# A change to a kernel

A Trainium2 kernel in raw Bass. Each change is traced through the code before it is run; then its result is given, and at the end why.

## The inputs

From the reference program:

~~~python
D_MODEL = 1024
BATCH = 1
SEQ = 1024
DEPTH = 1
DEC_BATCH = 8
DEC_SEQ = 8
PAST_LEN = 256
PAGE_SIZE = 128
CONV_WIDTH = D_MODEL // 2
SB_HEADS = 8
SB_HEAD_DIM = 64
SB_WIDTH = SB_HEADS * SB_HEAD_DIM
KSIZE = 3
D_FF = 2816
PLE_DIM = 256
Q_BLOCK = 128
EPS = 1e-6
SB_BIAS_INIT = -6.0
IN_SIZES = [CONV_WIDTH] * 3 + [SB_WIDTH] * 3 + [D_MODEL] * 2
N_IN = sum(IN_SIZES)
IN_SPLITS = np.cumsum(IN_SIZES)[:-1].tolist()
kernel_name = "gated_shortconv_stickbreaking_convffn_decode_step"
_drawn_inputs = setup_inputs
def setup_inputs(seed: int = 0) -> dict:
    key = jax.random.key(seed)
    ks = iter(jax.random.split(key, 40))
    f32 = jnp.float32
    n_pages = PAST_LEN // PAGE_SIZE
    n_used = DEC_BATCH * n_pages
    n_pool = n_used + n_used // 4
    def nrm(shape, scale=1.0):
        return jax.random.normal(next(ks), shape, f32) * scale
    def gain(shape):
        return 1.0 + 0.05 * jax.random.normal(next(ks), shape, f32)
    x_prompt = nrm((BATCH, SEQ, D_MODEL))
    x_sample = nrm((DEC_BATCH, DEC_SEQ, D_MODEL))
    cache_k = nrm((DEPTH, n_pool, PAGE_SIZE, SB_HEADS, SB_HEAD_DIM))
    cache_v = nrm((DEPTH, n_pool, PAGE_SIZE, SB_HEADS, SB_HEAD_DIM))
    state_conv = nrm((DEPTH, DEC_BATCH, KSIZE - 1, CONV_WIDTH))
    state_ffn_conv = nrm((DEPTH, DEC_BATCH, KSIZE - 1, 2 * D_FF))
    page_table = jax.random.permutation(next(ks), n_pool)[:n_used].reshape(DEC_BATCH, n_pages).astype(jnp.int32)
    p_prompt = nrm((DEPTH, BATCH, SEQ, PLE_DIM))
    p_sample = nrm((DEPTH, DEC_BATCH, DEC_SEQ, PLE_DIM))
    return {
        "x_prompt": x_prompt, "x_sample": x_sample,
        "cache_k": cache_k, "cache_v": cache_v,
        "state_conv": state_conv, "state_ffn_conv": state_ffn_conv,
        "page_table": page_table, "p_prompt": p_prompt, "p_sample": p_sample,
        "g_pre_mix": gain((DEPTH, D_MODEL)),
        "w_in": nrm((DEPTH, D_MODEL, N_IN), D_MODEL ** -0.5),
        "w_conv_a": nrm((DEPTH, KSIZE, CONV_WIDTH), KSIZE ** -0.5),
        "w_a": nrm((DEPTH, CONV_WIDTH, D_MODEL), CONV_WIDTH ** -0.5),
        "w_b": nrm((DEPTH, SB_WIDTH, D_MODEL), SB_WIDTH ** -0.5),
        "sb_bias": SB_BIAS_INIT + nrm((DEPTH, SB_HEADS), 0.1),
        "w_o": nrm((DEPTH, D_MODEL, D_MODEL), D_MODEL ** -0.5),
        "g_post_mix": gain((DEPTH, D_MODEL)),
        "g_pre_ffn": gain((DEPTH, D_MODEL)),
        "w_up": nrm((DEPTH, D_MODEL, 2 * D_FF), D_MODEL ** -0.5),
        "w_conv_f": nrm((DEPTH, KSIZE, 2 * D_FF), KSIZE ** -0.5),
        "b_conv_f": nrm((DEPTH, 2 * D_FF), 0.01),
        "w_down": nrm((DEPTH, D_FF, D_MODEL), D_FF ** -0.5),
        "g_post_ffn": gain((DEPTH, D_MODEL)),
        "w_ple": nrm((DEPTH, PLE_DIM, D_MODEL), PLE_DIM ** -0.5),
        "g_ple_gate": gain((DEPTH, D_MODEL)),
        "w_ple_gate": nrm((DEPTH, D_MODEL, D_MODEL), D_MODEL ** -0.5),
        "g_post_ple": gain((DEPTH, D_MODEL)),
    }
def setup_inputs(seed=0):
    import zlib
    import numpy as np
    out = dict(_drawn_inputs(seed))
    spreads = {}
    factors = {'sb_bias': 8.0, 'b_conv_f': 7.739, 'g_ple_gate': 5.719}
    for name, (base, spread) in spreads.items():
        noise = np.random.default_rng([zlib.crc32(name.encode()), seed]).standard_normal(out[name].shape)
        drawn = base * np.exp(spread * noise) if base else spread * noise
        out[name] = __import__('jax').numpy.asarray(drawn.astype(out[name].dtype))
    for name, factor in factors.items():
        out[name] = (out[name] * factor).astype(out[name].dtype)
    return out
~~~

## The kernel

This version passes the check below. Parts that the changes do not touch are left out, as marked.

~~~python
from contextlib import ExitStack, contextmanager
import concourse.bass as bass
from concourse import mybir
F32 = mybir.dt.float32
F32R = mybir.dt.float32r
I32 = mybir.dt.int32
ALU = mybir.AluOpType
ACT = mybir.ActivationFunctionType
ds = bass.ds
P = 128
D = 1024
KD = D // P
SEQ = 1024
NB, NT = 8, 8
NS = NB * NT
TOK = SEQ + NS
GROUPS = [(0, 384), (384, 384), (768, 320)]
NG = 3
BLK = SEQ // P
CW = 512
NC4 = CW // P
# ... lines 22 to 24 left out
PAGES = 2
EPS = 1e-6
SCALE = 64 ** -0.5
BIG = 1.0e30
FAR = -BIG / SCALE
# ... lines 30 to 54 stand in the diff
    for units in ([3] * 40 + [6] * 8 + [3] * 8 + [(27, 3)] + [3] * 3 + [3, 3, 12, 12, 3, 3] * 10 + [12] * 2
                  + [(6, 12), (3, 12)] + [3] * 8):
        gap, k = units if isinstance(units, tuple) else (0, units)
        n += gap + k
        ends.append(n)
    return ends
ENDS = job_ends()
LAST_UP = NC4 * 10 + 8 + 8 + 4 + 60 - 1
WIDE0, WIDE1 = ENDS[NC4 * 10 + 16] - 3, ENDS[LAST_UP + 2]
XHI1 = 2 * NC4 + KD * NG
XHI2 = XHI1 + KD * NG + NFF + 2 * NG
class Count:
    def __init__(self):
        self.base, self.turn = 0, None
    def at(self, d=0):
        v = self.base + d
        return v if self.turn is None else v + self.turn
    def step(self, k=1):
        self.base += k
        return self.at()
@contextmanager
def loop(eng, n, adds):
    with eng.Fori(0, n) as it:
        before = {c: c.base for c in adds}
        for c, per in adds.items():
            c.turn = it * per
        yield it
        for c, per in adds.items():
            assert c.base - before[c] == per, (list(adds.values()), [x.base - before[x] for x in adds])
            c.turn = None
    for c, per in adds.items():
        c.base = before[c] + n * per
def build(nc, inp, out, gate_spill):
    with ExitStack() as ctx:
        def sem(name):
            return ctx.enter_context(nc.semaphore(name))
        BASE = 16512
        TOP = 229368
        def at(name, shape, offset, dt=F32):
            size = 4
            for x in shape[1:]:
                size *= x
            assert BASE + offset + size <= TOP, (name, offset + size)
            return nc.alloc_sbuf_tensor_at(name, shape, dt, offset=BASE + offset)
# ... lines 99 to 101 left out
            def take(self, name, shape, dt=F32):
                size = 4
                for x in shape[1:]:
                    size *= x
                t = at(name, shape, self.p, dt)
                self.p += (size + 31) // 32 * 32
                assert self.p <= self.end, (name, self.p, self.end)
                return t
# ... lines 110 to 115 left out
        ch, cl, oh, ol = (a.take(n, [P, NC4, TOK], F32R) for n in ("ch", "cl", "oh", "ol"))
        y = at("y", [P, KD, TOK], R1)
        xn2 = at("xn2", [P, BLK, D], R1 + ACTS)
        a = Region(R1 + ACTS, R2)
        fh, fl = a.take("fh", [P, 2, TOK], F32R), a.take("fl", [P, 2, TOK], F32R)
        pn = at("pn", [P, BLK + 1, PLE], R2 - 9 * PLE * 4)
        ple = at("ple", [P, KD, TOK], R1 + ACTS)
        on = at("on", [P, 2, 3, D], R1 + ACTS)
        xn = at("xn", [P, BLK + 1, D], R2)
        cout = at("cout", [P, NC4, TOK], R2)
        oT = at("oT", [P, NC4, TOK], R2 + NC4 * TOK * 4)
# ... lines 127 to 134 left out
        ident = a.take("ident", [P, P])
# ... lines 136 to 139 left out
        farb = a.take("farb", [P, 2, P])
        fars = a.take("fars", [P, 384])
        bfars = a.take("bfars", [P, 384])
        gains = a.take("gains", [P, 6 * KD])
        bias = a.take("bias", [P, 8])
        bias2 = a.take("bias2", [P, 8])
        qbd = a.take("qbd", [P, NB, 2, NT])
# ... lines 147 to 153 left out
        xn2s = a.take("xn2s", [NS, D])
        trif, compf = a.take("trif", [P, P]), a.take("compf", [P, P])
        gnat = a.take("gnat", [6 * KD, P])
        brow = a.take("brow", [1, 8])
        a = Region(R2 + ACTS, R3)
        qh, kh = a.take("qh", [P, TOK], F32R), a.take("kh", [P, TOK], F32R)
        qf, kf = at("qf", [P, TOK], a.p), at("kf", [P, TOK], a.p + TOK * 4)
        ql, kl = a.take("ql", [P, TOK], F32R), a.take("kl", [P, TOK], F32R)
# ... lines 162 to 173 stand in the diff
        lh = [a2.take(f"lh{i}", [P, 512], F32R) for i in range(2)]
        aa = [a2.take(f"aa{i}", [P, 512]) for i in range(2)]
        cwr = a2.take("cwr", [2 * NB + 3, P])
        so = a2.take("so", [P, 18])
        sot = a2.take("sot", [2 * NB, 2, P])
        cwt = a2.take("cwt", [P, 19])
        pgt = a2.take("pgt", [1, NB * PAGES], I32)
        ks = a2.take("ks", [P, NS])
# ... lines 182 to 198 left out
        banks = [nc.alloc_psum_tensor(f"bank{i}", [P, 512], F32) for i in range(8)]
# ... lines 200 to 202 left out
        sb_ = banks[3:5]
        pb_ = banks[5:7]
        mb_ = banks[6:8]
        ob_ = banks[7]
# ... lines 207 to 218 left out
        so_out = sem("so_out")
# ... lines 220 to 230 left out
        a_m = sem("a_m")
        a_abs, a_exp, a_ln, a_lhi, a_a = (sem(n) for n in ("a_abs", "a_exp", "a_ln", "a_lhi", "a_a"))
# ... lines 233 to 235 left out
        a_xhi = sem("a_xhi")
# ... lines 237 to 245 left out
        d_qbd = sem("d_qbd")
        d_qk = sem("d_qk")
        d_z, d_sp, d_llo, d_sub = (sem(n) for n in ("d_z", "d_sp", "d_llo", "d_sub"))
        d_so = sem("d_so")
# ... lines 250 to 252 left out
        d_mrg = sem("d_mrg")
        d_cg = sem("d_cg")
        d_act = sem("d_act")
        d_e = sem("d_e")
        sp_held, pe_held = sem("sp_held"), sem("pe_held")
# ... lines 258 to 263 stand in the diff
        ck = inp["cache_k"].rearrange("l n p h d -> (l n) p (h d)")
        cvv = inp["cache_v"].rearrange("l n p h d -> (l n) p (h d)")
        NPOOL = ck.shape[0]
        w_in = inp["w_in"].rearrange("l (k p) n -> p (l k) n", p=P)
        w_a = inp["w_a"].rearrange("l (k p) n -> p (l k) n", p=P)
# ... lines 269 to 284 left out
        cp_o = out["conv_prompt"].rearrange("l n t c -> (l n t) c")
        cs_o = out["conv_sample"].rearrange("l b t c -> (l b t) c")
        fp_o = out["ffn_conv_prompt"].rearrange("l n t c -> (l n t) c")
        fs_o = out["ffn_conv_sample"].rearrange("l b t c -> (l b t) c")
        IN_COLS = [(3 * CW, P), (4 * CW, P), (5 * CW, P), (CW, P), (2 * CW, P), (0, P),
                   (6 * CW, 2 * P), (6 * CW + P, 2 * P), (6 * CW + D, 2 * P), (6 * CW + D + P, 2 * P)]
        NIN = len(IN_COLS)
        NJOBS = NIN * NC4 + 8 + 8 + 4 + 60 + 2 + 2 + 8
        def block_rows(b):
            return P if b < BLK else NS
# ... lines 295 to 309 left out
        def _(sp):
# ... lines 311 to 334 left out
            for g in range(NG):
                bs = [b for b in group_blocks(g) if b < BLK]
                sp.dma_start(xn[:, bs[0]:bs[-1] + 1, :], xp[:, bs[0]:bs[-1] + 1, :]).then_inc(x_in[g], 16)
                if g == NG - 1:
                    sp.dma_start(xn[0:NS, BLK, :], xsm).then_inc(x_in[g], 16)
# ... lines 340 to 349 left out
            def rows_in(c):
                sp.dma_start(cwr[0:2 * NB, :], st_c[:, ds(c * P, P)]).then_inc(cwr_in, 16)
                sp.dma_start(cwr[2 * NB:2 * NB + 3, :], wc[:, ds(c * P, P)]).then_inc(cwr_in, 16)
            def cached(c, q, dst, src, done):
                for i in range(4):
# ... lines 355 to 357 left out
                    sp.dma_start(dst(q, i), src[ds(page, 1), :, ds(c * P, P)].rearrange("o p d -> p (o d)")).then_inc(done, 16)
            def keys(c, q):
                cached(c, q, lambda q, i: pk[:, q % 2, i, :], ck, pk_in[q % 2])
            def values(c, q):
                cached(c, q, lambda q, i: pv[:, 4 * q + i, :], cvv, pv_in)
# ... lines 363 to 419 left out
            def gates(m, s):
                for h in range(2):
                    sp.dma_start(gat[2 * s + h][:, :], gate_spill[ds(h * KD + m, 1), :, :].rearrange("o p t -> p (o t)")).then_inc(gat_in[s], 16)
# ... lines 423 to 467 left out
            sp.dma_start(pn[:, 0:BLK, :], pp).then_inc(p_in, 16)
            sp.dma_start(pn[0:NS, BLK, :], psm).then_inc(p_in, 16)
# ... lines 470 to 483 left out
        def _(pool):
# ... lines 485 to 503 left out
            g.memset(qbd[:, :, :, :], 0.0).then_inc(g_const, 1)
# ... lines 505 to 532 left out
            pool.wait_ge(a_m, 1)
# ... lines 534 to 613 left out
        def _(act):
            s_ = nc.scalar
            me = Count()
            job, unit, sqn, mis, rtn = Count(), Count(), Count(), Count(), Count()
# ... lines 618 to 623 left out
            fld = Count()
# ... lines 625 to 629 left out
            def whi():
# ... lines 631 to 634 left out
                s_.activation(wh[s][:, :], raw[s][:, :], ACT.Copy).then_inc(a_hi, 1)
                job.step()
            pmn = Count()
            def evac(ops, done=None, b=None):
                b = mb_[mis.base % 2] if b is None else b
                mis.step()
                if done is None:
                    act.wait_ge(p_m, pmn.step())
                else:
                    act.wait_ge(p_av, done)
                for i, (dst, src) in enumerate(ops(b)):
                    ins = s_.activation(dst, src, ACT.Copy)
                ins.then_inc(a_m, 1)
            def square(src, gr):
# ... lines 649 to 652 left out
                s_.activation(sq[k % 2][:, 0:GROUPS[gr][1]], src, ACT.Square).then_inc(a_sq, 1)
            def square_summed(src, gr, i):
# ... lines 655 to 660 left out
                s_.activation(sq[k % 2][:, 0:GROUPS[gr][1]], src, ACT.Square).then_inc(a_sq, 1)
            def rsqrt(summed=False):
                for gr in range(NG):
# ... lines 664 to 667 left out
                    then(s_.activation(part(rt[:, :], gr), part(ms[:, :], gr), ACT.Ln))
                    s_.activation(part(rt[:, :], gr), part(rt[:, :], gr), ACT.Exp, scale=-0.5).then_inc(a_rt, 1)
            def tables(name):
                s_.preload_act_table_set(name)
            tables("natural_log_exp_and_others")
            for gr in range(NG):
                for k in range(KD):
                    act.wait_ge(p_unit, unit.step())
                    b = ub[(unit.base - 1) % 3][:, 0:GROUPS[gr][1]]
                    s_.activation(part(xh[:, k, :], gr), b, ACT.Copy)
                    square_summed(b, gr, gr * KD + k)
                if gr == 0:
                    evac(lambda b: [(gains[:, :], b[:, 0:6 * KD])])
                    evac(lambda b: [(bias[:, :], b[:, 0:8])])
# ... lines 682 to 685 left out
            stn = [Count() for _ in range(NG)]
            for g in range(NG):
                act.sem_inc(stg_out[g], 16)
                stn[g].base = 16
            vno, soo, att = Count(), Count(), Count()
            def pair(c):
                def rounded(hi, src, u):
                    for g in range(NG):
                        act.wait_ge(d_unit, punit.at(u + g + 1))
# ... lines 695 to 705 stand in the diff
                    if kind == 0:
                        act.wait_ge(stg_out[g], stn[g].at())
                        dst = stg[g][:, :].rearrange("p (b n) -> p b n", n=P)
                    else:
                        dst = vn[:, 3 * g:3 * g + 3, :]
                    def ops(b):
# ... lines 712 to 714 left out
                        return [(dst[:, 0:2, :], b[:, 0:2, :]), (dst[0:NS, 2, :], b[0:NS, 2, :])]
                    evac(ops, b=ob_)
                    act.wait_ge(a_m, mis.at())
                    o, os_, sm = (kp_o, ks_o, stg_out[g]) if kind == 0 else (vp_o, vs_o, vn_out)
                    nb = 3 if g < 2 else 2
                    act.dma_start(o[:, 3 * g:3 * g + nb, ds(c * P, P)], dst[:, 0:nb, :]).then_inc(sm, 16)
                    if g == 2:
                        act.dma_start(os_[:, ds(c * P, P)], dst[0:NS, 2, :]).then_inc(sm, 16)
                    if kind == 0:
                        stn[g].step(16 if g < 2 else 32)
# ... lines 725 to 727 left out
                for g in range(NG):
                    stn[g].step(64)
                for n in range(SLOTS):
                    if n >= 1 and n - 1 < NSTEP:
                        s = n - 1
                        w = step_shape(s)[1]
                        act.wait_ge(d_sp, att.at(s + 1))
                        if s - 2 in COMPS:
                            act.wait_ge(p_comp, cmp.at(COMPS.index(s - 2) + 1))
                        elif s >= 2:
                            act.wait_ge(p_tri, att.at(s - 1))
                        s_.activation(lh[s % 2][:, 0:w], tt[s % 3][:, 0:w], ACT.Copy).then_inc(a_lhi, 1)
                    if n >= 2 and n - 2 < NSTEP:
# ... lines 741 to 749 stand in the diff
                            act.wait_ge(p_comp, cmp.at(COMPS.index(n - 3) + 1))
                        elif n >= 3:
                            act.wait_ge(p_tri, att.at(n - 2))
                        w = step_shape(n)[1]
                        t = tt[n % 3][:, 0:w]
                        s_.activation(t, z[n % 3][:, 0:w], ACT.Abs).then_inc(a_abs, 1)
                        act.wait_ge(a_abs, att.at(n + 1))
                        s_.activation(t, t, ACT.Exp, scale=-1.0).then_inc(a_exp, 1)
                        act.wait_ge(a_exp, att.at(n + 1))
                        s_.activation(t, t, ACT.Ln, bias=1.0).then_inc(a_ln, 1)
                    if FILL_AT.get(n, 1) % 3 == 0:
                        whi()
# ... lines 762 to 799 stand in the diff
            act.wait_ge(p_unit, ENDS[39])
            act.wait_ge(d_unit, ENDS[39])
            for src, dst in ((cout, ch), (oT, oh)):
                for k in range(NC4):
                    s_.activation(dst[:, k, :], src[:, k, :], ACT.Copy).then_inc(a_xhi, 1)
                    xhn.step()
            gn = [Count(), Count()]
            mrg = Count()
            tables("sigmoid_and_others")
            def merge(s):
                act.wait_ge(gat_in[s], gn[s].step(32))
                for h in range(2):
                    s_.activation(gat[2 * s + h][:, :], gat[2 * s + h][:, :], ACT.Sigmoid).then_inc(a_sig, 1)
            def merge_hi(m):
                for gr in range(NG):
                    act.wait_ge(d_x, mrg.step())
                    s_.activation(part(bh[:, ds(m, 1), :].rearrange("p o t -> p (o t)"), gr), ma[gr][:, 0:GROUPS[gr][1]],
# ... lines 817 to 819 left out
            with loop(act, 4, {fld: 12, job: 2, mrg: 6, xhn: 6, gn[0]: 32, gn[1]: 32}) as t:
# ... lines 821 to 824 left out
                fld.step(12)
            unit.base += 48
            def squares(m):
                for gr in range(NG):
                    act.wait_ge(d_unit, unit.step())
                    square(part(y[:, ds(m, 1), :].rearrange("p o t -> p (o t)"), gr), gr)
# ... lines 831 to 834 left out
            with loop(act, 4, {fld: 6, job: 2, unit: 6, sqn: 6, gsn: 6}) as t:
# ... lines 836 to 838 left out
                fld.step(6)
# ... lines 840 to 842 left out
            def update(done, n):
                for gr in range(NG):
                    for k in range(KD):
                        act.wait_ge(done, n.step())
                        s_.activation(part(bh[:, k, :], gr), part(y[:, k, :], gr), ACT.Copy).then_inc(a_xhi, 1)
# ... lines 848 to 853 left out
            def rows(pr):
                evac(lambda b: [(fw[pr][:, :, :], b[:, 0:40].rearrange("p (h n) -> p h n", h=2))])
            def gelu():
                act.wait_ge(d_cg, cgn.step())
                s_.activation(cg[:, :], cg[:, :], ACT.Gelu_apprx_tanh).then_inc(a_gelu, 1)
            def act_hi(k):
                act.wait_ge(d_act, acn.step())
                s_.activation(fh[:, k, :], cg[:, :], ACT.Copy).then_inc(a_xhi, 1)
                xhn.step()
            def states(t):
                act.wait_ge(so_out, soo.at())
                evac(lambda b: [(fsot[:, :, :], b[0:18, 0:2 * P].rearrange("r (h n) -> r h n", h=2))])
                act.wait_ge(a_m, mis.at())
                for h in range(2):
                    act.dma_start(fp_o[:, ds(t * P + h * FF, P)], fsot[0:2, h, :]).then_inc(so_out, 16)
                    act.dma_start(fs_o[:, ds(t * P + h * FF, P)], fsot[2:18, h, :]).then_inc(so_out, 16)
# ... lines 870 to 897 left out
            act.wait_ge(so_out, soo.at())
# ... lines 899 to 910 left out
            for i in range(2 * NG):
                act.wait_ge(p_unit, unit.step())
                gr, k = i // 2, i % 2
                s_.activation(part(ph[:, k, :], gr), ub[(unit.base - 1) % 3][:, 0:GROUPS[gr][1]], ACT.Copy).then_inc(a_xhi, 1)
# ... lines 915 to 928 left out
            def gate(m):
                for gr in range(NG):
                    act.wait_ge(d_unit, unit.step())
                    t = tmp[gr][:, 0:GROUPS[gr][1]]
                    s_.activation(t, t, ACT.Sigmoid).then_inc(a_sig, 1)
# ... lines 934 to 948 left out
            for i in range(NG * KD):
# ... lines 950 to 955 left out
                if gr < 2:
                    s_.activation(o, b, ACT.Copy).then_inc(a_nat, 1)
                else:
                    s_.activation(o[:, 0:2, :], b[:, 0:2, :], ACT.Copy)
                    s_.activation(o[0:NS, 2, :], b[0:NS, 2, :], ACT.Copy).then_inc(a_nat, 1)
# ... lines 961 to 964 left out
                elif k % 4 == 3 and gr == 2:
                    act.wait_ge(a_nat, i + 1)
                    act.dma_start(yp_o[:, 3 * gr:BLK, half], on[:, 0, 0:2, half]).then_inc(y_out[0], 16)
                    act.dma_start(ys_o[:, half], on[0:NS, 0, 2, half]).then_inc(y_out[0], 16)
        @block.vector
        def _(dve):
# ... lines 971 to 1019 left out
            pm, mis, att, stn, son = Count(), Count(), Count(), [Count() for _ in range(NG)], Count()
# ... lines 1021 to 1041 left out
            def pair(c):
# ... lines 1043 to 1055 left out
                for h in range(2):
                    rows = slice(64 * h, 64 * h + 64)
                    ins = v.tensor_copy(qbd[rows, :, h, :], qf[rows, SEQ:TOK].rearrange("p (b q) -> p b q", q=NT))
                ins.then_inc(d_qbd, 1)
                wlo()
                def rest(lo, src, hi, gr, copied):
                    dve.wait_ge(a_qk, qkn.step())
                    if gr == NG - 1:
                        dve.wait_ge(d_qbd, qbn.at(copied))
# ... lines 1065 to 1070 left out
                v.tensor_copy(ks[:, :], kf[:, SEQ:TOK]).then_inc(d_qbd, 1)
                wlo()
                dve.wait_ge(p_m, pm.at(5))
                for gr in range(NG):
                    scaled(part(vT[:, :], gr), bank(gr), gr)
                    dve.wait_ge(p_m, pm.at(6 + gr))
# ... lines 1077 to 1080 left out
                def fill(i):
# ... lines 1082 to 1086 left out
                    if i == 0:
                        for g in range(NG):
                            dve.wait_ge(stg_out[g], stn[g].at(16 if g < 2 else 32))
                        v.memset(uc[:, 0:2], 0.0)
                        dve.wait_ge(a_m, mis.at(1))
# ... lines 1092 to 1097 left out
                    elif kind == 1:
                        scaled(tm1[:, 0:w], b, gr)
                        dve.wait_ge(d_unit, unit.at())
                        for d, cols in padded(uc, gr):
                            then(v.tensor_tensor(d, like(tm1[:, 0:w][:, cols], d), d, ALU.mult))
                        if gr == 2:
                            cc = cout[:, ds(c, 1), :].rearrange("p o t -> p (o t)")
                            wts = [cwt[:, 16 + j:17 + j] for j in range(3)]
                            dve.wait_ge(p_m, pm.at(0))
                            v.tensor_copy(so[:, 0:2], uc[:, SEQ:SEQ + 2])
                            v.tensor_copy(so[:, 2:18].rearrange("p (b t) -> p b t", t=2), us[:, :, NT:NT + 2]).then_inc(d_so, 1)
                            taps.append(conv(uc, split_cols(cc), wts, None, None))
                    elif kind == 2:
                        scaled(tm1[:, 0:w], b, gr)
                        dve.wait_ge(d_unit, unit.at())
                        cc = part(cout[:, ds(c, 1), :].rearrange("p o t -> p (o t)"), gr)
                        then(v.tensor_tensor(cc, cc, tm1[:, 0:w], ALU.mult))
                    else:
                        dve.wait_ge(stg_out[gr], stn[gr].at((16 if gr < 2 else 32) + 16 * (kind - 3)))
                        scaled(stg[gr][:, 0:w], b, gr)
                for n in range(SLOTS):
                    if n >= 1 and n - 1 < NSTEP:
                        s = n - 1
                        w = step_shape(s)[1]
                        dve.wait_ge(a_ln, att.at(s + 1))
                        t = tt[s % 3][:, 0:w]
                        v.scalar_tensor_tensor(out=t, in0=z[s % 3][:, 0:w], scalar=0.0, in1=t, op0=ALU.max, op1=ALU.add).then_inc(d_sp, 1)
                    if n >= 2 and n - 2 < NSTEP:
                        s = n - 2
                        o, w = step_shape(s)[:2]
                        dve.wait_ge(p_tri, att.at(s + 1))
                        v.tensor_tensor(z[s % 3][:, 0:w], z[s % 3][:, 0:w], pb_[s % 2][:, o:o + w], ALU.subtract).then_inc(d_sub, 1)
                    if n < NSTEP:
                        _, w, dg, _, _ = step_shape(n)
                        dve.wait_ge(p_s, att.at(n + 1))
                        if n >= 3:
# ... lines 1134 to 1145 stand in the diff
                    if n >= 1 and n - 1 < NSTEP:
                        s = n - 1
                        w = step_shape(s)[1]
                        dve.wait_ge(a_lhi, att.at(s + 1))
                        v.tensor_tensor(ll[s % 3][:, 0:w], tt[s % 3][:, 0:w], f(lh[s % 2][:, 0:w]), ALU.subtract).then_inc(d_llo, 1)
# ... lines 1151 to 1157 left out
                att.step(NSTEP)
                mis.step(M_ITER)
                pm.step(PM_ITER)
                for gr in range(NG):
                    stn[gr].step(80 if gr < 2 else 96)
            mis.base = pm.base = 2
            for g in range(NG):
                stn[g].base = 16
            with loop(dve, NC4, {job: NIN, unit: 3 * NIN, mis: M_ITER, pm: PM_ITER, att: NSTEP, stn[0]: 80, stn[1]: 80,
                                 stn[2]: 96, qkn: 2 * NG, qbn: 2, me: PAIR_SELF}) as c:
                pair(c)
            dve.wait_ge(d_self, me.at())
            for src, hi, lo in ((cout, ch, cl), (oT, oh, ol)):
                for k in range(NC4):
# ... lines 1172 to 1174 left out
            def merge(m, s):
# ... lines 1176 to 1187 left out
                for gr in range(NG):
                    dve.wait_ge(a_xhi, xhn.step())
                    hi = part(bh[:, ds(m, 1), :].rearrange("p o t -> p (o t)"), gr)
                    lo = part(bl[:, ds(m, 1), :].rearrange("p o t -> p (o t)"), gr)
                    v.tensor_tensor(lo, ma[gr][:, 0:GROUPS[gr][1]], f(hi), ALU.subtract).then_inc(d_mrg, 1)
                dve.wait_ge(d_mrg, mg.step(NG))
            with loop(dve, 4, {job: 2, unit: 12, xhn: 6, sg: 4, mg: 6}) as t:
# ... lines 1195 to 1197 left out
            def plain(m):
                for gr in range(NG):
                    b = bank(gr)
                    v.tensor_copy(part(y[:, ds(m, 1), :].rearrange("p o t -> p (o t)"), gr), b).then_inc(d_unit, 1)
            with loop(dve, 4, {job: 2, unit: 6}) as t:
# ... lines 1203 to 1242 left out
            def states_in(pr, back):
                dve.wait_ge(a_m, mf.at(back))
# ... lines 1245 to 1263 left out
            def states_out(back):
                dve.wait_ge(p_m, pmf.at(back))
# ... lines 1266 to 1269 left out
                ins.then_inc(d_so, 1)
# ... lines 1271 to 1370 left out
        def _(pe):
            t_ = nc.tensor
            job, unit, mis, att, cmp = Count(), Count(), Count(), Count(), Count()
# ... lines 1374 to 1402 left out
            def stat():
                for gr in range(NG):
                    b = free_bank()[:, 0:GROUPS[gr][1]]
                    pe.wait_ge(g_ss, ssn.base)
                    t_.matmul(b, ones[:, :], part(ss[:, :], gr), start=True, stop=True).then_inc(p_unit, 1)
            ssn, sqn = Count(), Count()
            ssn.base = 2
            def summed(i):
# ... lines 1411 to 1413 left out
                t_.matmul(banks[3 + gr][:, 0:GROUPS[gr][1]], ones[:, :], sq[j % 2][:, 0:GROUPS[gr][1]],
                          start=(k == 0), stop=(k == KD - 1), skip_group_check=True).then_inc(p_sum, 1)
            def misc():
                pe.wait_ge(a_m, mis.at(-1))
                b = mb_[mis.base % 2]
                mis.step()
                return b
            pe.wait_ge(g_const, 2)
            def turned(b, src, rows=P):
                return t_.transpose(b, src, ident[0:rows, 0:rows])
            def x_turned(gr, k, nat, smp):
                b = free_bank()
                for j, bl_ in enumerate(group_blocks(gr)):
                    if bl_ < BLK:
                        ins = turned(b[:, j * P:(j + 1) * P], nat[:, bl_, k * P:(k + 1) * P])
                    else:
                        ins = turned(b[:, j * P:j * P + NS], smp[:, k * P:(k + 1) * P], NS)
                ins.then_inc(p_unit, 1)
            for i in range(NG * KD + 2):
                gr, k = i // KD, i % KD
                if i < NG * KD:
                    if k == 0:
                        pe.wait_ge(x_in[gr], 32 if gr == 2 else 16)
                    x_turned(gr, k, xn, xn[0:NS, BLK, :])
                if i >= 2:
                    summed(i - 2)
                if i == KD:
                    pe.wait_ge(const_in, 16 * 7)
                    t_.transpose(mb_[0][:, 0:6 * KD], gnat[:, :], ident[0:6 * KD, 0:6 * KD]).then_inc(p_m, 1)
                    t_.matmul(mb_[1][:, 0:8], ones[0:1, :], brow[:, :], start=True, stop=True).then_inc(p_m, 1)
                    mis.base = 2
            pe.wait_ge(d_const, 1)
            cwn, pkn, pvn, son, qn, qkn = Count(), [Count(), Count()], Count(), Count(), Count(), Count()
            def pair():
                u0 = unit.base
                def once():
                    pe.wait_ge(a_m, mis.at())
                    mis.step()
                    return ob_
                b = once()
                pe.wait_ge(cwr_in, cwn.step(32))
                pe.sem_inc(pe_held, 1)
                turned(b[:, 0:19], cwr[:, :], 19).then_inc(p_m, 1)
                def past(q):
                    b = once()
                    pe.wait_ge(pk_in[q % 2], pkn[q % 2].step(64))
                    for i in range(4):
                        ins = turned(b[:, i * P:(i + 1) * P], pk[:, q % 2, i, :])
                    ins.then_inc(p_m, 1)
                def new_rows(src, u, gr):
                    pe.wait_ge(d_unit, unit.at(u + gr + 1 - (unit.base - u0)))
                    b = once()
                    for j, bl_ in enumerate(group_blocks(gr)):
# ... lines 1467 to 1472 stand in the diff
                past(0)
                begin_job()
# ... lines 1475 to 1513 stand in the diff
                def within(s):
                    o, w, dg, first, last = step_shape(s)
# ... lines 1516 to 1522 stand in the diff
                            c = pb_[s % 2][:, j * P:(j + 1) * P]
                            ins = both(c, tri, s, j * P, (j + 1) * P, j == 0)
                            for i in range(j):
                                ins = both(c, full, s, i * P, (i + 1) * P, False)
                        ins.then_inc(p_tri, 1)
                def rest(s):
                    o, w, dg, first, last = step_shape(s)
                    pe.wait_ge(d_sub, att.at(s + 1))
                    both(pb_[s % 2][:, o:o + w], comp, s, 0, w, False).then_inc(p_comp, 1)
                def values(j):
                    o, w, dg, first, last = step_shape(j)
                    if first:
                        obank[0] = once()
                    b, kb = obank[0], STEPS[j][1]
# ... lines 1537 to 1555 stand in the diff
                        if gr == 0:
                            begin_job()
                        fbank[0] = free_bank()[:, 0:GROUPS[gr][1]]
                    (h, l), xhi, xlo, b = tall(s, k), part(xh[:, k, :], gr), part(xl[:, k, :], gr), fbank[0]
                    t_.matmul(b, h, xhi, start=(k == 0), stop=False, skip_group_check=True)
                    t_.matmul(b, h, xlo, start=False, stop=False, skip_group_check=True)
                    ins = t_.matmul(b, l, xhi, start=False, stop=(k == KD - 1), skip_group_check=True)
                    if k == KD - 1:
# ... lines 1564 to 1581 stand in the diff
                        rest(n - 2)
# ... lines 1583 to 1591 stand in the diff
            def branches(s, first=False):
                begin_job()
                for i, (hi, lo) in enumerate(((ch, cl), (oh, ol))):
                    if not first:
                        for gr in range(NG):
                            tile(gr, s, hi, lo, range(NC4 * i, NC4 * (i + 1)), NC4 * i)
                        continue
                    bs = [free_bank()[:, 0:GROUPS[gr][1]] for gr in range(NG)]
                    for k in range(NC4):
                        h, l = tall(s, NC4 * i + k)
                        pe.wait_ge(d_xlo, NC4 * i + k + 1)
                        for gr, b in enumerate(bs):
                            xhi, xlo = part(hi[:, k, :], gr), part(lo[:, k, :], gr)
                            t_.matmul(b, h, xhi, start=(k == 0), stop=False, skip_group_check=True)
                            t_.matmul(b, h, xlo, start=False, stop=False, skip_group_check=True)
                            ins = t_.matmul(b, l, xhi, start=False, stop=(k == NC4 - 1), skip_group_check=True)
                            if k == NC4 - 1:
# ... lines 1609 to 1611 left out
            with loop(pe, 3, {job: 2, unit: 12}):
# ... lines 1613 to 1615 left out
            for gr in range(NG):
                b = free_bank()[:, 0:GROUPS[gr][1]]
                for k in range(KD):
                    pe.wait_ge(d_mrg, NG * k + gr + 1)
                    (h, l), xhi, xlo = tall(0, k), part(bh[:, k, :], gr), part(bl[:, k, :], gr)
                    t_.matmul(b, h, xhi, start=(k == 0), stop=False)
                    t_.matmul(b, h, xlo, start=False, stop=False)
                    ins = t_.matmul(b, l, xhi, start=False, stop=(k == KD - 1))
# ... lines 1624 to 1627 left out
            with loop(pe, 3, {job: 2, unit: 6}):
# ... lines 1629 to 1642 left out
            xlo.base = 2 * NC4
# ... lines 1644 to 1650 left out
            def rows_turned():
# ... lines 1652 to 1656 left out
                ins.then_inc(p_m, 1)
            def states_turned():
                pe.wait_ge(d_so, son.step())
# ... lines 1660 to 1662 left out
                ins.then_inc(p_m, 1)
# ... lines 1664 to 1769 left out
~~~

## The check

Each version is built for the chip and then run in the instruction-level simulator with its race detector on. The run must end, and the outputs must be finite and agree with the reference within bounds. A version can fail by a data race, a semaphore race, a deadlock, NaN or inf, wrong values, a read of memory that it has not written, or a refusal by the build. The simulator fills memory that was never written with NaN and refuses most reads of bytes that still belong to an earlier tile.

## Change 1, to the kernel above

~~~diff
--- before.py
+++ after.py
@@ -30,25 +30,30 @@
 UW = SEQ + 2 + NB * (NT + 2)
 US = SEQ + 2
 GAINS = ["g_pre_mix", "g_post_mix", "g_pre_ffn", "g_post_ffn", "g_ple_gate", "g_post_ple"]
-STEPS = [(qh, kb, h) for qh in range(2) for kb in range(4 * qh + 3, -1, -1) for h in range(2)]
-NPS = len(STEPS)
-NSTEP = NPS + 1
-SAMPLE = NPS
+STEPS = [None] + [(qh, kb, h) for qh in range(2) for kb in range(4 * qh + 3, -1, -1) for h in range(2)]
+NSTEP = len(STEPS)
+SAMPLE = 0
+SAMPLE_SLOT = 12
 SLOTS = NSTEP + 3
 IN_FILL = 21
 PIECES = IN_FILL * KD // SLOTS
 assert PIECES * SLOTS == IN_FILL * KD
 AHEAD = 1
 FILL_AT = {(KD * i + KD - 1) // PIECES: i for i in range(IN_FILL)}
-M_ITER = 16
-PM_ITER = 13
+M_ITER = 14
+PM_ITER = 12
 def step_shape(s):
     if s == SAMPLE:
         return 0, 384, True, True, True
     qh, kb, _ = STEPS[s]
     q0 = max(kb * P, qh * 512)
     return q0 - qh * 512, qh * 512 + 512 - q0, kb >= 4 * qh, kb == 4 * qh + 3, kb == 0
-LASTS = [s for s in range(NPS) if step_shape(s)[4] and s % 2]
+FIRSTS = [s for s in range(1, NSTEP, 2) if step_shape(s)[3]]
+LASTS = [s for s in range(2, NSTEP, 2) if step_shape(s)[4]]
+def out_count(s):
+    if s == SAMPLE:
+        return LASTS[0] + 1
+    return s if s <= LASTS[0] else s + 1
 COMPS = [s for s in range(NSTEP) if not step_shape(s)[4]]
 def job_ends():
     n, ends = KD * NG, []
@@ -162,12 +167,13 @@
         vT = a.take("vT", [P, TOK])
         pk = at("pk", [P, 2, 4, P], a.p - TOK * 4)
         vn = a.take("vn", [P, BLK + 1, P])
-        pkT = a.take("pkT", [P, PAGES * NB * P])
+        pkT = a.take("pkT", [P, 2, 4 * P])
+        tm1 = a.take("tm1", [P, 384])
+        aas = a.take("aas", [P, 384])
         a2 = Region(R3T, RTOP)
         pv = a2.take("pv", [P, PAGES * NB, P])
         uc = at("uc", [P, UW], a2.p)
         stg = [a2.take(f"stg{i}", [P, 384]) for i in range(NG)]
-        tm1 = a2.take("tm1", [P, 384])
         z = [a2.take(f"z{i}", [P, 512]) for i in range(3)]
         ll = [at(f"ll{i}", [P, 512], a2.p + i * 2048, F32R) for i in range(3)]
         tt = [a2.take(f"tt{i}", [P, 512]) for i in range(3)]
@@ -258,6 +264,7 @@
         p_unit = sem("p_unit")
         p_m = sem("p_m")
         p_sum = sem("p_sum")
+        p_pages = sem("p_pages")
         p_s, p_tri, p_comp, p_av = (sem(n) for n in ("p_s", "p_tri", "p_comp", "p_av"))
         xp = inp["x_prompt"].rearrange("n (b p) d -> p (n b) d", p=P)
         xsm = inp["x_sample"].rearrange("b t d -> (b t) d")
@@ -695,11 +702,14 @@
                         s_.activation(part(hi[:, :], g), part(src[:, :], g), ACT.Copy).then_inc(a_qk, 1)
                 evac(lambda b: [(cwt[:, :], b[:, 0:19])], b=ob_)
                 whi()
-                evac(lambda b: [(pkT[:, 0:512], b[:, :])], b=ob_)
+                evac(lambda b: [(pkT[:, 0, :], b[:, :])], b=ob_)
                 whi()
                 rounded(qh, qf, 0)
                 for q in range(1, 4):
-                    evac(lambda b: [(pkT[:, q * 512:(q + 1) * 512], b[:, :])], b=ob_)
+                    if q >= 2:
+                        act.wait_ge(p_pages, pgn.at(q - 1))
+                    evac(lambda b: [(pkT[:, q % 2, :], b[:, :])], b=ob_)
+                pgn.step(4)
                 whi()
                 rounded(kh, kf, 3)
                 def natural(kind, g):
@@ -741,9 +751,10 @@
                         s = n - 2
                         w = step_shape(s)[1]
                         act.wait_ge(d_sub, att.at(s + 1))
-                        if s >= 2:
-                            act.wait_ge(p_av, att.at(s - 1))
-                        s_.activation(aa[s % 2][:, 0:w], z[s % 3][:, 0:w], ACT.Exp).then_inc(a_a, 1)
+                        if s >= 3:
+                            act.wait_ge(p_av, att.at(out_count(s - 2)))
+                        a = aas if s == SAMPLE else aa[s % 2]
+                        s_.activation(a[:, 0:w], z[s % 3][:, 0:w], ACT.Exp).then_inc(a_a, 1)
                     if n < NSTEP:
                         act.wait_ge(d_z, att.at(n + 1))
                         if n - 3 in COMPS:
@@ -762,38 +773,36 @@
                     if n < NG - 1:
                         natural(1, n + 1)
                     s = n - 3
-                    if s == SAMPLE:
+                    if s in LASTS:
+                        qh_ = STEPS[s][0]
+                        evac(lambda b: [(oT[:, ds(c, 1), qh_ * 512:qh_ * 512 + 512].rearrange("p o t -> p (o t)"), b[:, :])],
+                             att.at(out_count(s)), ob_)
+                    if n == SAMPLE_SLOT:
                         def ops(b):
                             src = b[:, 0:P].rearrange("p (b h q) -> p b h q", b=NB, h=2)
-                            r = []
+                            r = [(sot[0:2, 0, :], b[0:2, P:2 * P]), (sot[:, 1, :], b[0:2 * NB, 2 * P:3 * P])]
                             for h in range(2):
                                 rows = slice(64 * h, 64 * h + 64)
                                 r.append((oT[rows, ds(c, 1), SEQ:TOK].rearrange("p o (b q) -> p (o b) q", q=NT), src[rows, :, h, :]))
                             return r
-                        evac(ops, att.at(s + 1), ob_)
-                    elif s in LASTS:
-                        qh_ = STEPS[s][0]
-                        evac(lambda b: [(oT[:, ds(c, 1), qh_ * 512:qh_ * 512 + 512].rearrange("p o t -> p (o t)"), b[:, :])],
-                             att.at(s + 1), ob_)
+                        act.wait_ge(p_m, pmn.step())
+                        evac(ops, att.at(out_count(SAMPLE)), ob_)
+                        act.wait_ge(a_m, mis.at())
+                        act.dma_start(cp_o[:, ds(c * P, P)], sot[0:2, 0, :]).then_inc(so_out, 16)
+                        act.dma_start(cs_o[:, ds(c * P, P)], sot[:, 1, :]).then_inc(so_out, 16)
+                        soo.step(32)
                 vno.step(64)
                 att.step(NSTEP)
                 cmp.step(len(COMPS))
                 fld.step(3 * NIN)
                 punit.step(3 * NIN)
-                evac(lambda b: [(sot[0:2, 0, :], b[0:2, 0:P])], b=ob_)
-                act.wait_ge(a_m, mis.at())
-                act.dma_start(cp_o[:, ds(c * P, P)], sot[0:2, 0, :]).then_inc(so_out, 16)
-                evac(lambda b: [(sot[:, 1, :], b[0:2 * NB, 0:P])], b=ob_)
-                act.wait_ge(a_m, mis.at())
-                act.dma_start(cs_o[:, ds(c * P, P)], sot[:, 1, :]).then_inc(so_out, 16)
-                soo.step(32)
                 act.wait_ge(vn_out, vno.at())
                 act.wait_ge(so_out, soo.at())
-            punit = Count()
+            punit, pgn = Count(), Count()
             punit.base = KD * NG
             cmp = Count()
             turn_jobs = (NIN, 3 * NIN)
-            with loop(act, NC4, {fld: 3 * NIN, punit: 3 * NIN, job: NIN, mis: M_ITER, pmn: PM_ITER, att: NSTEP, cmp: len(COMPS), stn[0]: 80, stn[1]: 80,
+            with loop(act, NC4, {fld: 3 * NIN, punit: 3 * NIN, pgn: 4, job: NIN, mis: M_ITER, pmn: PM_ITER, att: NSTEP, cmp: len(COMPS), stn[0]: 80, stn[1]: 80,
                                  stn[2]: 96, vno: 64, soo: 32}) as c:
                 pair(c)
             unit.base += 3 * NIN * NC4
@@ -1134,12 +1143,13 @@
                             dve.wait_ge(a_a, att.at(n - 2))
                         zz, b = z[n % 3], sb_[n % 2]
                         o = 0
-                        if n < SAMPLE and dg:
+                        h = (n - 1) % 2
+                        if n != SAMPLE and dg:
                             o = P
-                            ins = v.scalar_tensor_tensor(out=zz[:, 0:P], in0=b[:, 0:P], scalar=SCALE, in1=farb[:, n % 2, :],
+                            ins = v.scalar_tensor_tensor(out=zz[:, 0:P], in0=b[:, 0:P], scalar=SCALE, in1=farb[:, h, :],
                                                          op0=ALU.mult, op1=ALU.add)
                         if o < w:
-                            off = bias2[:, n % 2:n % 2 + 1] if n < SAMPLE else 0.0
+                            off = bias2[:, h:h + 1] if n != SAMPLE else 0.0
                             ins = v.tensor_scalar(zz[:, o:w], b[:, o:w], SCALE, off, ALU.mult, ALU.add)
                         ins.then_inc(d_z, 1)
                     i = FILL_AT.get(n)
@@ -1467,6 +1477,20 @@
                         w = block_rows(bl_)
                         ins = turned(b[0:w, j * P:(j + 1) * P], src[:, bl_ * P:bl_ * P + w])
                     ins.then_inc(p_m, 1)
+                flat = qbd[:, :, :, :].rearrange("p b h q -> p (b h q)")
+                sbank = sb_[SAMPLE % 2]
+                def masks():
+                    pe.wait_ge(d_qbd, qn.at(1))
+                    t_.matmul(sbank[:, 0:384], ident[:, :], bfars[:, :], start=True, stop=True, skip_group_check=True)
+                def pages(q):
+                    for i in range(4):
+                        e = 4 * q + i
+                        ins = t_.matmul(sbank[:, P + 16 * e:P + 16 * e + 16], pkT[:, q % 2, i * P:(i + 1) * P],
+                                        flat[:, 16 * (e % NB):16 * (e % NB) + 16], start=False, stop=True, skip_group_check=True)
+                    ins.then_inc(p_pages, 1)
+                def new_keys():
+                    pe.wait_ge(d_qbd, qn.step(2))
+                    t_.matmul(sbank[0:NS, 0:P], ks[:, :], flat, start=False, stop=True, skip_group_check=True).then_inc(p_s, 1)
                 begin_job()
                 for gr in range(NG):
                     tile(gr, (job.base - 1) % 2, xh, xl)
@@ -1475,39 +1499,34 @@
                 for gr in range(NG):
                     tile(gr, (job.base - 1) % 2, xh, xl)
                     past(gr + 1)
+                    if gr == 0:
+                        masks()
+                    pages(gr)
                 begin_job()
                 for gr in range(NG):
                     tile(gr, (job.base - 1) % 2, xh, xl)
                     new_rows(kf, 3, gr)
+                    if gr == 0:
+                        pages(3)
+                    if gr == 1:
+                        new_keys()
                 new_rows(vT, 6, 0)
                 obank = {}
                 def scores(j):
                     o, w, dg, first, last = step_shape(j)
-                    if j >= 2:
-                        pe.wait_ge(d_z, att.at(j))
-                    if j == 0:
+                    pe.wait_ge(d_z, att.at(j))
+                    if j == FIRSTS[0]:
                         pe.wait_ge(d_qk, qkn.at(2 * NG - 1))
-                    elif first:
+                    elif j == FIRSTS[1]:
                         pe.wait_ge(d_qk, qkn.at(2 * NG))
                     qh_, kb, _ = STEPS[j]
                     q0, keys = qh_ * 512 + o, slice(kb * P, (kb + 1) * P)
                     for i, (k, q) in enumerate(((kh, qh), (kh, ql), (kl, qh))):
                         for h in range(2):
                             rows = slice(64 * h, 64 * h + 64)
-                            ins = t_.matmul(sb_[h][:, 0:w], k[rows, keys], q[rows, q0:q0 + w], start=(i == 0), stop=(i == 2))
+                            ins = t_.matmul(sb_[(j + h) % 2][:, 0:w], k[rows, keys], q[rows, q0:q0 + w], start=(i == 0), stop=(i == 2))
                             if i == 2:
                                 ins.then_inc(p_s, 1)
-                def sample_scores():
-                    b = sb_[SAMPLE % 2]
-                    pe.wait_ge(d_z, att.at(SAMPLE - 1))
-                    pe.wait_ge(d_qbd, qn.step(2))
-                    flat = qbd[:, :, :, :].rearrange("p b h q -> p (b h q)")
-                    t_.matmul(b[:, 0:384], ident[:, :], bfars[:, :], start=True, stop=True, skip_group_check=True)
-                    t_.matmul(b[0:NS, 0:P], ks[:, :], flat, start=False, stop=True, skip_group_check=True)
-                    for e in range(PAGES * NB):
-                        ins = t_.matmul(b[:, P + 16 * e:P + 16 * e + 16], pkT[:, e * P:(e + 1) * P],
-                                        flat[:, 16 * (e % NB):16 * (e % NB) + 16], start=False, stop=True, skip_group_check=True)
-                    ins.then_inc(p_s, 1)
                 def both(out_, w_, s, a, b_, start):
                     t_.matmul(out_, w_[:, :], lh[s % 2][:, a:b_], start=start, stop=False, skip_group_check=True)
                     return t_.matmul(out_, w_[:, :], ll[s % 3][:, a:b_], start=False, stop=True, skip_group_check=True)
@@ -1516,7 +1535,7 @@
                     pe.wait_ge(d_llo, att.at(s + 1))
                     if first and s >= 2:
                         pe.wait_ge(d_sub, att.at(s - 1))
-                    if s < SAMPLE:
+                    if s != SAMPLE:
                         both(pb_[s % 2][:, o:o + w], tri, s, 0, w, first).then_inc(p_tri, 1)
                     else:
                         for j in range(3):
@@ -1537,19 +1556,23 @@
                     for h in range(2):
                         pe.wait_ge(a_a, att.at(j + h + 1))
                         rows = slice(64 * h, 64 * h + 64)
-                        t_.matmul(b[rows, o:o + w], vn[:, kb, rows], aa[h][:, 0:w], start=first, stop=last,
+                        t_.matmul(b[rows, o:o + w], vn[:, kb, rows], aa[(j + h) % 2][:, 0:w], start=first, stop=last,
                                   skip_group_check=True).then_inc(p_av, 1)
-                def sample_values():
-                    s = SAMPLE
-                    pe.wait_ge(a_a, att.at(s + 1))
-                    b = once()
+                def conv_states(b):
+                    pe.wait_ge(d_so, son.step())
+                    turned(b[0:2, P:2 * P], so[:, 0:2])
+                    turned(b[0:2 * NB, 2 * P:3 * P], so[:, 2:18]).then_inc(p_m, 1)
+                def sample_new(b):
+                    pe.wait_ge(a_a, att.at(SAMPLE + 1))
                     pe.wait_ge(pv_in, pvn.step(256))
-                    t_.matmul(b[:, 0:P], vn[0:NS, BLK, :], aa[s % 2][0:NS, 0:P], start=True, stop=False, skip_group_check=True)
-                    for e in range(PAGES * NB):
+                    t_.matmul(b[:, 0:P], vn[0:NS, BLK, :], aas[0:NS, 0:P], start=True, stop=False, skip_group_check=True)
+                def sample_pages(b, q):
+                    for e in range(4 * q, 4 * q + 4):
                         c = 16 * (e % NB)
-                        ins = t_.matmul(b[:, c:c + 16], pv[:, e, :], aa[s % 2][:, P + 16 * e:P + 16 * e + 16],
+                        ins = t_.matmul(b[:, c:c + 16], pv[:, e, :], aas[:, P + 16 * e:P + 16 * e + 16],
                                         start=False, stop=(e == PAGES * NB - 1), skip_group_check=True)
-                    ins.then_inc(p_av, 1)
+                    if q == 3:
+                        ins.then_inc(p_av, 1)
                 def piece(i, k):
                     gr, s = i % 3, (job.base - (0 if i % 3 == 0 and k == 0 else 1)) % 2
                     if k == 0:
@@ -1564,18 +1587,22 @@
                         ins.then_inc(p_unit, 1)
                 fbank = [None]
                 for n in range(SLOTS):
-                    if n == SAMPLE:
-                        sample_scores()
-                    elif n < NPS and n % 2 == 0:
+                    if n % 2 and n < NSTEP:
                         scores(n)
-                    if n - 3 == SAMPLE:
-                        sample_values()
-                    elif n >= 4 and n % 2 == 0 and n - 4 < NPS:
+                    if n % 2 and 0 < n - 4 < NSTEP and n - 4 != FIRSTS[1]:
                         values(n - 4)
-                    for q in range(PIECES * n, PIECES * (n + 1)):
-                        if q == PIECES * n + AHEAD and 0 <= n - 2 < NSTEP:
+                    for i in range(PIECES):
+                        if i == AHEAD and 0 <= n - 2 < NSTEP:
                             within(n - 2)
-                        piece(*divmod(q, KD))
+                        piece(*divmod(PIECES * n + i, KD))
+                        if n == SAMPLE_SLOT and 1 <= i <= 4:
+                            if i == 1:
+                                b = once()
+                                conv_states(b)
+                                sample_new(b)
+                            sample_pages(b, i - 1)
+                        if i == 3 and n - 4 == FIRSTS[1]:
+                            values(n - 4)
                     if n < NG - 1:
                         new_rows(vT, 6, n + 1)
                     if n - 2 in COMPS:
@@ -1583,9 +1610,6 @@
                 att.step(NSTEP)
                 cmp.step(len(COMPS))
                 qkn.step(2 * NG)
-                pe.wait_ge(d_so, son.step())
-                turned(once()[0:2, 0:P], so[:, 0:2]).then_inc(p_m, 1)
-                turned(once()[0:2 * NB, 0:P], so[:, 2:18]).then_inc(p_m, 1)
             with loop(pe, NC4, {job: NIN, unit: 3 * NIN, mis: M_ITER, att: NSTEP, cmp: len(COMPS), cwn: 32,
                                 pkn[0]: 128, pkn[1]: 128, pvn: 256, son: 1, qn: 2, qkn: 2 * NG}):
                 pair()
~~~

### Trace

1. Hunks in order.
- Constants: `STEPS` gains a leading `None`, SAMPLE 24 becomes 0, `SAMPLE_SLOT = 12`, M_ITER 16 to 14, PM_ITER 13 to 12, and FIRSTS, LASTS and `out_count` change.
- SBUF: `pkT` becomes two halves, `tm1` moves from a2 to a, `aas` is new.
- Semaphores: `p_pages` is new.
- ACT: pkT evacuation waits on `p_pages`; the exp writes `aas` or `aa`; the LASTS evacuation precedes a sample evacuation at slot 12 that includes the conv states; the tail evacuations go.
- DVE: the head index becomes `(n - 1) % 2`.
- PE: `masks`, `pages` and `new_keys` move into the k and v jobs; scores and values run on odd slots; the sample values run inside slot 12; the tail transposes go.

2. Constants. There are 8 + 16 = 24 prompt steps plus one, so NSTEP = 25, SLOTS = 28 and PIECES = 168/28 = 6. Steps 1 to 8 are the first half and 9 to 24 the second. FIRSTS = [1, 9] and LASTS = [8, 24]. `step_shape(0)` returns before it unpacks `None`.

3. Space. In region a, `pkT` was 8192 B. The new trio takes 4096 + 1536 + 1536 = 7168 B, so region a shrinks. In a2, `uc` needs 1106 * 4 = 4424 B and lies over the three stg buffers at 4608 B. It therefore stops short of z, which now begins where tm1 was.

4. Does `once()` match the evacuations?
- PE: cwr 1, past 4, kf rows 3, vT rows 3 (total 11), values(1) 12, sample 13, values(9) 14.
- ACT: cwt 1, pkT 4, natural 6 (11), slot 11 for s = 8 (12), slot 12 sample (13), slot 27 for s = 24 (14).
- The orders agree and M_ITER = 14 on both sides. For p_m, 11 plus one from `conv_states` gives 12. ACT takes the twelfth with `act.wait_ge(p_m, pmn.step())`, and a call with `done` does not step it again.

5. Can the halved pkT be overwritten or read early? `pages(gr)` follows `past(gr + 1)`, whose `once()` waits for the evacuation of past(gr), so half gr % 2 is filled. `pages(3)` follows `new_rows(kf, 3, 0)`, whose `once()` waits for the fourth evacuation. ACT writes q = 2 after `p_pages` at 1 and q = 3 after 2; both increments precede the PE waits that need those evacuations. There is no cycle. In the next trip, q = 0 on ACT comes after the slot 27 evacuation, which waits for p_av 25, and PE issued pages(3) far before that. The loop entry `pgn: 4` matches four increments.

6. Is qbd ready, and can its wait block? `masks` waits for d_qbd `qn.at(1)`, set after the q tiles of job 1. DVE makes that copy before its a_qk wait. ACT gives a_qk from `rounded(qh, qf, 0)` before any p_pages wait. `new_keys` waits for the second increment, made by the `ks` copy, which needs the k tiles of job 2; it stands after tile 1 of job 3. DVE reaches that copy without waiting on a job 3 result. `qn.step(2)` steps once. PE has passed `pe.wait_ge(d_const, 1)`; the writer of bfars is left out.

7. Bank 3 (`sb_[0]`) is held from job 2 to slot 0. The first trip used it for square sums, whose result scales qf, and d_qbd comes after that. In later trips its last user is step 24, read by DVE before d_z; PE passed d_llo for step 24 in `within(24)`. The start=True mask writes 384 columns on all partitions, so the bits are set and the later start=False matmuls add, as the Trainium skill's PSUM page states. No other start lands in that bank until `scores(1)`, which waits for d_z at 1, the sample's read.

8. Scores and heads. scores(1) writes h 0 to `sb_[1]` (p_s 2) and h 1 to `sb_[0]` (p_s 3). DVE step 1 reads `sb_[1]` with h = 0 and step 2 reads `sb_[0]` with h = 1. The last call is scores(23), for 23 and 24. qk waits: 5 increments cover q in full and k groups 0 and 1, enough for columns and keys 0 to 511; step 9 waits for 6.

9. p_av order. values(1), (3), (5) and (7) at slots 5, 7, 9 and 11 give 1 to 8. The sample in slot 12 gives 9. values(9) in slot 13 at i = 3 gives 10 and 11. `out_count(8)` = 8, `out_count(0)` = 9, `out_count(9)` = 10 and `out_count(24)` = 25 agree.
- aa reuse: s = 3 writes `aa[1]` after p_av 1, which read `aa[1]`. s = 10 writes `aa[0]` after 8, and s = 11 writes `aa[1]` after 10.
- s = 1 and 2 write with no wait in the trip, but ACT has passed p_av 25 of the last trip. `aas` is covered by the same line.

10. Could slots 11 to 13 form a cycle? PE slot 11 needs a_a 9, made by ACT in slot 10. The ACT slot 11 evacuation needs p_av 8, from PE slot 11. PE slot 12 `once()` needs that evacuation, d_so from DVE slot 7 (fill 5, 47 // 6 = 7) and a_a 1. ACT slot 12 then needs p_m and p_av 9, both from PE slot 12. PE slot 13 needs d_z 13 from DVE slot 12, which needs a_a 10 from ACT slot 11; `within(11)` needs ACT slot 12's work ahead of its evacuation. ACT slot 13 waits for p_av 10, issued after within(11). Every edge goes back.

11. The pv load is awaited at slot 12 instead of 27. Were its last DMA queued on SP behind a weight load that frees only in a late slot, PE would hang. The SP order is left out, so nothing printed shows that.

12. pb, lh and tt with the sample first. pb_[0] takes the sample (start at j = 0), then step 2 after d_sub 1 through `if first and s >= 2`. lh[0] for s = 2: 0 is not in COMPS, so ACT waits for p_tri 1; tt[0] at n = 3 likewise waits for p_tri 1. For s = 3, `COMPS.index(1) + 1` = 1 follows `rest(1)` in PE slot 3. Across the restart, s = 9 and 10 wait for d_sub 8 and 9, which frees each bank.

13. Bank 7 in slot 12. The transposes fill columns 128:256 on 2 rows and 256:384 on 16 rows. `sample_new` then starts on columns 0:128, which clears bits but not data. The page matmuls add on columns 0:128, and pieces between them use other banks. ACT reads exactly those row and column ranges. `sot` is sent after a_m and rewritten only after so_out. DVE rewrites `so` after `pm.at(0)`, now counting all 12 p_m of the last trip. vn is complete before values(1), since its `once()` waits for the eleventh evacuation.

14. Later phases over region a. The old pkT tail was read by PE in slot 24; tm1 is last used near slot 11 and aas in slot 12. Anything ordered after the old read therefore comes later than these. Operands of the moved instructions keep their engines and memories.

15. Weighing. All counts, bank handovers and the new order close on printed lines. The riskiest new access is the pkT half rewritten for q = 2 and 3, closed by `act.wait_ge(p_pages, pgn.at(q - 1))`. What remains is the unseen SP order of the pv loads, a possible hang. The forecast is a pass.

Verdict before the run: it passes the check (chance of passing: 83 in 100).

### Result

The version failed with a data race.

~~~text
RaceCondition: Single-core race (core 0)
READ(oT_64) without proper synchronization with prior op WRITE(oT_64) which is Activation instruction #737, but this READ is only synchronized with Activation instructions through #736.
Prior Instruction I-3245 : ACT Activation out=[dt.float32@oT_64_set:R[Activation_tmp_3243][[4352, 128], [1, 512]]] in=[dt.float32@bank7_set:[[512, 128], [1, 512]], 0, 1, 0] func=ActivationFunctionType.Copy  update:S[a_m]++1
Current Instruction I-3267 : ACT Activation out=[dt.float32r@oh_53_set+3264:[[4352, 128], [1, 1088]]] in=[dt.float32@oT_64_set+3264:[[4352, 128], [1, 1088]], 0, 1, 0] func=ActivationFunctionType.Copy  update:S[a_xhi]++1
~~~

## Trying a fix

The prior line is I-3245, ACT's 512-column copy from `bank7` to `oT`, instruction #737, adding 1 to `a_m`. The current line is I-3267, ACT's copy of `oT` at +3264 = 3 * 1088, row k = 3, into `oh`. The writer is the slot 27 evacuation for s = 24 in the last trip. Formerly the tail's two conv-state evacuations and their `act.wait_ge(a_m, mis.at())` followed it; the change moved them to slot 12, so nothing printed waits for #737. `p_unit` and `d_unit` do not count it. Rows 0 to 2 are covered by later trips' `a_m` waits. The repair needs the full `a_m` count before the reads. One wait after the loop serves, since no trip reads `oT`; the other moved outputs, both halves of `sot`, keep their wait.

~~~diff
--- before.py
+++ after.py
@@ -809,4 +809,5 @@
             act.wait_ge(p_unit, ENDS[39])
             act.wait_ge(d_unit, ENDS[39])
+            act.wait_ge(a_m, mis.at())
             for src, dst in ((cout, ch), (oT, oh)):
                 for k in range(NC4):
~~~

After four trips `mis.at()` is 2 + 4 * 14 = 58, exactly the evacuations issued, the last being #737. PE has already supplied its `p_av`, so the wait cannot block, and no count or space changes. ACT's `a_xhi` then carries the order on to DVE's likely wait before `ol`. The remaining risk is a second race that this one hid, in left-out loads over the reused regions or the `pv` order. Chance of passing: 85 in 100.

The patched version passed the check.

The run confirms that the message is gone and that no second race stood behind it in the simulator; the patched version was not run on a chip. The patch cures the fault for the check and keeps the change whole. It holds the four `cout` copies back too, which need no such wait; placed between the `cout` and `oT` copies, the wait would hold back only the `oT` copies. That DVE waits before `ol` rests on left-out lines.

## Why change 1 failed

The deciding rule comes from the message: between two ACT compute instructions the checker takes no order from the engine's own queue alone, so a read of what ACT itself wrote needs a wait that covers the write or an explicit drain. Before the change the wait after the last conv-state evacuation counted every earlier ACT evacuation, the writes of `oT` included.

A chip is likely unharmed (not run). Seven ACTIVATEs of 1088 elements stand between the pair. The Trainium skill's ScalarE page measures about 93 ns of overlap between neighbours, against about 1.1 µs for each.

On a chip. Only the checker objects to this; by the code and the pages no harm to the result on a chip follows (not run).

The trace in hindsight. No step visited the reads of `oT` after the loop. Step 1 recorded "the tail evacuations go" but not the two `act.wait_ge(a_m, mis.at())` lines that went with them.

Step 4 listed "slot 27 for s = 24 (14)" as the last evacuation and checked only that counts and order agree. Step 14, "Later phases over region a", looked at reused memory and not at consumers of the results. Step 15's "All counts, bank handovers and the new order close on printed lines" therefore claimed too much.

The code already showed the habit that was needed: it waits on `a_m` before ACT issues a DMA, and on `a_abs` before the next ACTIVATE reads the same tile.

Step 11's possible hang on the order of the pv loads did not occur: the patched version keeps the same PE order, and its simulator run ended.

To carry over. When a change moves or removes a semaphore wait, list the earlier writes and reads that the wait also covered and find a remaining wait or an explicit drain for each write before its next read or overwrite and for each read before the next overwrite, inside a loop or after it, accesses on the same engine included.
